# A change to a kernel

A Trainium2 kernel in raw Bass. Each change is traced through the code before it is run; then its result is given, and at the end why.

## The inputs

From the reference program:

~~~python
D_MODEL = 1024
BATCH = 1
SEQ = 256
DEPTH = 2
N_MIXERS = 2
N_POOL_LAYERS = (DEPTH + 1) // 2
N_MOBA_LAYERS = DEPTH // 2
POOL_WINDOWS = (2, 4, 8, 16)
N_POOL_GROUPS = len(POOL_WINDOWS)
POOL_GROUP = D_MODEL // N_POOL_GROUPS
HEAD_DIM = 64
N_HEADS = D_MODEL // HEAD_DIM
MOBA_BLOCK = 256
MOBA_TOPK = 3
Q_CHUNK = 128
NUM_BUCKETS = 32
MAX_DISTANCE = 1024
D_FF = 4 * D_MODEL
EPS = 1e-6
DEPTH_2 = 1
N_META = 16
GDN_HEADS = D_MODEL // 256
GDN_DK = 128
GDN_DV = 128
FOX_HEADS = D_MODEL // 128
FOX_DH = 64
D_MIX = GDN_HEADS * GDN_DV + FOX_HEADS * FOX_DH
CONV_K = 4
CHUNK = 64
BLOCK_Q = 128
D_FF_2 = -(-8 * D_MODEL // (3 * 256)) * 256
MASK_VALUE = -1e30
GDN_QKV = 2 * GDN_HEADS * GDN_DK + GDN_HEADS * GDN_DV
IN_SIZES = (GDN_HEADS * GDN_DK, GDN_HEADS * GDN_DK, GDN_HEADS * GDN_DV, GDN_HEADS * GDN_DV,
            GDN_HEADS, GDN_HEADS,
            FOX_HEADS * FOX_DH, FOX_HEADS * FOX_DH, FOX_HEADS * FOX_DH, FOX_HEADS)
D_IN = sum(IN_SIZES)
def setup_inputs(seed=0):
    out = dict(first_inputs(seed))
    for name, value in second_inputs(seed + 1).items():
        if name != "x":
            out[name + "_2"] = value
    return out
def setup_inputs(seed=0):
    import zlib
    import numpy as np
    out = dict(_drawn_inputs(seed))
    spreads = {}
    factors = {'norm_mix': 6.763,
     'norm_mlp': 3.533,
     'pool_scale': 3.283,
     'attn_norm_w_2': 3.532,
     'gdn_norm_w_2': 22.208,
     'ffn_norm_w_2': 12.621,
     'final_norm_w_2': 23.117,
     'fgate_b_2': 2.99}
    for name, (base, spread) in spreads.items():
        noise = np.random.default_rng([zlib.crc32(name.encode()), seed]).standard_normal(out[name].shape)
        drawn = base * np.exp(spread * noise) if base else spread * noise
        out[name] = __import__('jax').numpy.asarray(drawn.astype(out[name].dtype))
    for name, factor in factors.items():
        out[name] = (out[name] * factor).astype(out[name].dtype)
    return out
~~~

## The kernel

This version passes the check below. Parts that the changes do not touch are left out, as marked.

~~~python
import math
from contextlib import ExitStack
import numpy as np
import concourse.bass as bass
from concourse import mybir
F32 = mybir.dt.float32
F32R = mybir.dt.float32r
ALU = mybir.AluOpType
ACT = mybir.ActivationFunctionType
AX_X = mybir.AxisListType.X
P = 128
SEQ = 256
NM = SEQ // P
D = 1024
KD = D // P
META = 16
TT = META + SEQ
EPS = 1e-6
NEG = -1e30
R = 4
SLOT = 4096
# ... lines 22 to 25 left out
HEADS, DH = 16, 64
BUCKETS = 32
FH = 8
# ... lines 29 to 32 left out
N_POOL, N_MLP0, N_QKV, N_WO, N_MOD1, N_WO1, N_MLP1 = 4, 11, 41, 47, 48, 56, 57
MOD0_LOADS = [0, 1, 2, 3, 5, 6, 7, 8, 9, 10, 12, 13]
NMU, MUW = 8, 384
# ... lines 36 to 42 left out
def landed(n):
    s = slot_of(n)
    return s, 16 * len([i for i in range(n + 1) if slot_of(i) == s])
def build(nc, a, out):
    ctx = ExitStack()
    with ctx:
        def sb(name, shape, dt=F32):
            return ctx.enter_context(nc.sbuf_tensor(name, shape, dt))
        def sem(name):
            return ctx.enter_context(nc.semaphore(name))
        raw = sb("raw", [P, R, SLOT])
# ... lines 54 to 57 left out
        f_at = nc.sbuf_base
        hf = sb("hf", [P, KD, TT])
        H = sb("H", [P, KD, TT], F32R)
        L = sb("L", [P, KD, TT], F32R)
        gate = [sb(f"gate{i}", [P, D]) for i in range(2)]
        ident = sb("ident", [P, P])
        ones = sb("ones", [P, P])
        prow = sb("prow", [P, 2, P])
        pcol = sb("pcol", [P, 2, P])
# ... lines 67 to 83 left out
        ccol = sb("ccol", [P, 5, KD])
        modc = sb("modc", [P, 2, 48])
        mods = sb("mods", [P, 6, KD])
        stat = sb("stat", [P, 8, 4])
# ... lines 88 to 90 left out
        rsum = sb("rsum", [P, 32])
        rrec = sb("rrec", [P, 32])
# ... lines 93 to 95 left out
        def at(name, off_k, shape, dt=F32):
            n = int(np.prod(shape[1:]))
            w0 = int(off_k * 256)
            v = arena[0:shape[0], w0:w0 + n]
            if dt is not F32:
                v = v.bitcast(dt)
            if len(shape) == 3:
                v = v.rearrange("p (a b) -> p a b", a=shape[1])
            if len(shape) == 4:
                v = v.rearrange("p (a b c) -> p a b c", a=shape[1], b=shape[2])
            return v
        def fixed(base, name, off_k, shape):
            return nc.alloc_sbuf_tensor_at(name, shape, F32, offset=base + int(off_k * 1024))
        tok = at("tok", 0, [P, NM, D])
        act = at("act", 8, [P, 4, SEQ])
        relu = at("relu", 56, [P, 4, SEQ])
        zrow = sb("zrow", [1, P], mybir.dt.bfloat16)
# ... lines 113 to 131 stand in the diff
        yT = at("yT", 21.5, [P, 12, TT])
        fT = at("fT", 34.5, [P, 12, TT])
        zs = at("zs", 47.5, [P, NM, 512])
        masks = gate[0][:, :].rearrange("p (l c) -> p l c", l=8)
        ncT = at("ncT", 58, [FH, TT])
        cm0 = at("cm0", 8, [P, FH, META + P])
        cm1 = at("cm1", 12.75, [P, FH, TT])
        vt = fixed(f_at, "vt", 0, [P, NM, 512])
        vtm = fixed(f_at, "vtm", 4, [META, 512])
        t_f = fixed(f_at, "t_f", 6, [P, 2, 416])
        P_f = fixed(f_at, "P_f", 9.5, [P, 2, 416])
        PTa = at("PTa", 52, [P, 2, 384])
        PTb = at("PTb", 55.5, [META, 2, 256])
        rf = rsum
        k_t = fixed(f_at, "k_t", 4, [P, NM, GH, P])
        v_t = fixed(f_at, "v_t", 8, [P, NM, GH, P])
# ... lines 148 to 158 left out
        Kdm = fixed(w_at, "Kdm", 26, [META, GH, P])
        qsq = fixed(w_at, "qsq", 28, [P, NM, GH, P])
        DL = at("DL", 0, [P, NM, GH, P])
        E_ = at("E_", 4, [P, NM, GH, P])
        junk_o = fixed(f_at, "junk_o", 0, [P, NM * GH, P])
        Kd = at("Kd", 8, [P, NM, GH, P])
        R1 = at("R1", 12, [P, NM, GH, P])
        R2 = at("R2", 16, [P, NM, GH, P])
        QgT = at("QgT", 34.5, [P, NM, GH, P])
        Sst = at("Sst", 52, [P, GH, P])
        vn = at("vn", 54, [P, GH, P])
        um = at("um", 56, [META, GH, P])
        small = [at(f"small{i}", 58 + 0.25 * i, [P, GH, META]) for i in range(8)]
        Xm, dgm, TTm, Alm, Tm, DLm, Em, ATm = small
        ps = ctx.enter_context(nc.psum_tensor("ps", [P, 8, 512], F32))
# ... lines 174 to 181 stand in the diff
            r_done a_done th_done tl_done
            qkv_mm ev_act ev_dve s_mm t_set p_set pt_mm pt_ev o_mm o_ev rec_set out_st
            row_in xm_in sqm_done par2_in wsm_in mask_in made2 xp_done xnm_done mtr_done hfm_done
            sm_mm sm_set pj_mm pj_ev cv_ev vtm_ev on_sq ob_set conv silu_set tk_d tk_a nc_mm nc_set gs_mm gs_set bc_mm cm_raw cm_set
# ... lines 186 to 189 left out
        S = {n: sem(n) for n in NAMES.split()}
# ... lines 191 to 201 left out
        WIN_COLS = [0, 512, 1024, 1536, 2056, 2568, 3080]
        def before(n):
            return 16 * len([i for i in range(N_FFN) if slot_of(i) == n % R])
        def kview(s):
# ... lines 206 to 211 stand in the diff
            return sum(len(groups(i)) for i in range(1, lv)) + g
        block = ctx.enter_context(nc.Block())
        @block.sync
        def _(e):
            e.dma_start(prow[0:8, 1, :], a["c"].rearrange("b (r p) -> (b r) p", p=P)).then_inc(S["c_in"], 16)
            def load(slot, view, src):
                e.dma_start(view, src).then_inc(raw_in[slot], 16)
            def free_split(t):
                e.wait_ge(S["split_l"], 4 * t + 4)
            def load_mod0(u):
                n = MOD0_LOADS[u]
                if n >= R and n != 8:
                    e.wait_ge(S["mod_rd"], MOD0_LOADS.index(n - R) + 1)
                load(n % R, kview(n % R), wmod[0][:, :, 512 * u:512 * u + 512])
            load_mod0(0)
            e.dma_start(prow[0:96, 0, :], a["b_mod"].rearrange("l (r p) -> (l r) p", p=P)).then_inc(S["par_in"], 16)
            e.dma_start(prow[96:112, 0, :], a["norm_mix"].rearrange("l (r p) -> (l r) p", p=P)).then_inc(S["par_in"], 16)
            e.dma_start(prow[112:128, 0, :], a["norm_mlp"].rearrange("l (r p) -> (l r) p", p=P)).then_inc(S["par_in"], 16)
            e.dma_start(prow[8:16, 1, :], a["pool_scale"].rearrange("b (r p) -> (b r) p", p=P)).then_inc(S["par_in"], 16)
            e.dma_start(prow[16:24, 1, :], a["attn_norm_w_2"].rearrange("b (r p) -> (b r) p", p=P)).then_inc(S["par_in"], 16)
            e.dma_start(prow[24:32, 1, :], a["ffn_norm_w_2"].rearrange("b (r p) -> (b r) p", p=P)).then_inc(S["par_in"], 16)
            e.dma_start(prow[32:80, 1, :], a["conv_w_2"][0].rearrange("j (r p) -> (j r) p", p=P)).then_inc(S["par_in"], 16)
            e.dma_start(rb[0:BUCKETS, :], a["rel_bias"]).then_inc(S["rb_in"], 16)
            e.dma_start(oh[:, :], a["onehot"]).then_inc(S["oh_in"], 16)
            load_mod0(1)
            e.dma_start(x[:, :, :], a["x"][0].rearrange("(m p) d -> p m d", p=P)).then_inc(S["x_in"], 16)
            load_mod0(2)
            load_mod0(3)
            e.wait_ge(S["mod_rd"], 1)
# ... lines 241 to 245 left out
            e.wait_ge(S["mod_rd"], 7)
            load(N_MLP0 % R, kview(N_MLP0 % R), wup[0][:, :, 0:512])
            load_mod0(10)
            e.wait_ge(S["mod_rd"], 10)
# ... lines 250 to 255 left out
            with e.Fori(2, 8) as j:
# ... lines 257 to 260 left out
                for r in range(2):
                    e.wait_ge(S[("mod_acc", "mod_accb")[r]], (9, -1)[r] + j)
# ... lines 263 to 265 left out
            e.wait_ge(S["mod_accb"], 7)
            load(1, kview(1), wqkv[:, :, 0:512])
            e.wait_ge(S["mod_acc"], 17)
            load(0, kview(0), wqkv[:, :, 512:1024])
            for i in range(2, 7):
                free_split(T_QKV + (3 if i == 5 else i - 4))
                src = wqkv[:, :, 512 * i:512 * i + 512] if i < 6 else wo[:, :, 0:512]
                load(slot_of(N_QKV + i), kview(slot_of(N_QKV + i)), src)
            for u in range(NMU):
# ... lines 275 to 289 stand in the diff
                    s = (N_MLP1 + 1 + 2 * r) % R
                    load(s, kview(s), wup[1][:, :, bass.ds(512 * (2 * i + 1 + r), 512)])
                    free_split(T_MLP1 - 2 + 4 * i + 2 * r)
# ... lines 293 to 300 left out
            for i in range(9):
                if i == 0:
                    e.wait_ge(S["res_mul"], 12)
                    e.dma_start(gate[0][:, :], a["norm_final"].partition_broadcast(P)).then_inc(S["row_in"], 16)
                    e.wait_ge(S["t_set"], 2 * HEADS)
# ... lines 306 to 335 left out
            for m in range(NM):
                e.wait_ge(S["fin_set"], m + 1)
                e.dma_start(out[0, P * m:P * m + P, :], tok[:, m, :]).then_inc(S["out_st"], 16)
            e.wait_ge(S["out_st"], 16 * NM)
        @block.gpsimd
# ... lines 341 to 347 stand in the diff
            e.iota(inv16[:, :], [[1, 16]], base=1, channel_multiplier=0,
                   allow_small_or_imprecise_dtypes=True).then_inc(S["made"], 1)
            e.memset(zrow[:, :], 0.0).then_inc(S["made"], 1)
            e.memset(epsc[:, :], EPS).then_inc(S["made"], 1)
            e.wait_ge(S["made"], 6)
            e.memset(rb[BUCKETS:BUCKETS + 1, :], NEG).then_inc(S["made"], 1)
            e.wait_ge(S["f_sb"], 1)
            e.dma_start(scratch, ftab[:, :]).then_inc(S["f_out"], 16)
# ... lines 356 to 361 left out
            e.affine_select(out=wtri[:, :], in_=wtri[:, :], compare_op=ALU.is_ge, fill=0.0, base=-(META + P),
                            pattern=[[1, META + P + TT]], channel_multiplier=-1).then_inc(S["made2"], 1)
# ... lines 364 to 368 left out
            def residual():
                i = nres[0]
                nres[0] += 1
                for c in range(2):
                    e.wait_ge(S["res_mul"], 4 * i + c + 1)
                    e.tensor_tensor(x[:, 0, 512 * c:512 * c + 512], x[:, 0, 512 * c:512 * c + 512],
                                    tok[:, 0, 512 * c:512 * c + 512], ALU.add).then_inc(S["res_add"], 1)
            e.wait_ge(S["x_in"], 16)
# ... lines 377 to 385 left out
            e.wait_ge(S["f_out"], 16)
            e.dma_start(TB, bass.AP(tensor=scratch.tensor, offset=0, ap=[[1, P], [NDIST, HEADS], [1, SEQ]])
                        ).then_inc(S["tb_in"], 16)
            def gate_store(i, l, col, ready):
                e.wait_ge(S["mod_col"], ready)
                e.dma_start(gate_rows[i].rearrange("(r p) -> p r", p=P), modc[:, l, col:col + 8],
# ... lines 392 to 397 left out
            gate_store(0, 0, 40, 12)
            squares(3)
            gate_load(0, 1)
# ... lines 401 to 406 stand in the diff
            gate_load(2, 1)
            residual()
            with e.Fori(8, 16) as j:
                squares(j)
            residual()
            e.wait_ge(S["split_used"], 2 * T_WIN)
# ... lines 413 to 419 left out
            def bc(col, n, w):
                return col.unsqueeze(2).broadcast_to([n, GH, w])
            e.wait_ge(S["tk_d"], 8)
            e.wait_ge(S["split_used"], 2 * T_WIN + 2)
# ... lines 424 to 428 left out
            for i in range(2):
# ... lines 430 to 434 left out
                e.affine_select(out=cm1[:, hs, :], in_=cm1[:, hs, :], compare_op=ALU.is_ge, fill=NEG, base=META + P,
                                pattern=[[0, 4], [-1, TT]], channel_multiplier=1).then_inc(S["cm_set"], 1)
# ... lines 437 to 501 left out
        def _(e):
# ... lines 503 to 541 left out
            def to_hf(scale=None, shift=None):
                i = nfm[0]
                nfm[0] += 1
                for k in range(KD):
                    e.wait_ge(S["tr_done"], 4 * i + k // 2 + 1)
                    src = ps[:, 4 + k // 2, (k % 2) * SEQ:(k % 2 + 1) * SEQ]
                    if scale is None:
                        ins = e.activation(hf[:, k, META:TT], src, ACT.Copy)
                    elif shift is None:
                        ins = e.activation(hf[:, k, META:TT], src, ACT.Copy, scale=scale[:, k:k + 1])
                    else:
                        ins = e.activation(hf[:, k, META:TT], src, ACT.Identity,
                                           scale=scale[:, k:k + 1], bias=shift(k))
                    ins.then_inc(S["hf_done"], 1)
# ... lines 556 to 578 left out
            for g in range(4):
                e.wait_ge(S["pool_chain"], 4 + g + 1)
                e.activation(H[:, 2 * g:2 * g + 2, META:TT], hf[:, 2 * g:2 * g + 2, META:TT], ACT.Copy
                             ).then_inc(S["hs_h"], 1)
# ... lines 583 to 608 left out
            to_hf(mods[:, 2], lambda k: modc[:, 1, k:k + 1])
            split(T_QKV, *landed(N_QKV), cols=True, qs=(2, 3))
            for i in range(6):
# ... lines 612 to 615 left out
                if i < 4:
                    e.wait_ge(S["split_used"], 2 * (T_QKV + i) + 1)
                else:
                    e.wait_ge(S["qkv_mm"], i - 3)
                b = 2 * (i % 4)
                if i < 4:
# ... lines 622 to 628 stand in the diff
            for h in range(HEADS):
                for m in range(NM):
                    c0, w = ((256, 128), (0, 256))[m]
                    e.wait_ge(S["t_set"], 2 * h + m + 1)
# ... lines 633 to 643 stand in the diff
            e.wait_ge(S["mods_set"], 4)
            to_hf(mods[:, 3], lambda k: modc[:, 1, 24 + k:25 + k])
            split(T_MLP1, *landed(N_MLP1), cols=True, qs=(2, 3))
            for b in range(2):
# ... lines 648 to 658 left out
            e.activation(tokm, xm, ACT.Square, accum_out=stat[0:META, 0, NM:NM + 1]).then_inc(S["sqm_done"], 1)
            e.wait_ge(S["sqm_done"], 1)
            e.activation(stat[0:META, 1, NM:NM + 1], stat[0:META, 0, NM:NM + 1], ACT.Sqrt, scale=1.0 / D,
                         bias=epsc[0:META, :]).then_inc(S["sqm_done"], 1)
# ... lines 663 to 667 left out
            for i in range(7):
# ... lines 669 to 672 left out
                if i == 3:
# ... lines 674 to 680 left out
                    e.activation(tks[:, 3, :, :], tks[:, 2, :, :], ACT.Ln, bias=ones[:, 0:1]).then_inc(S["tk_a"], 1)
                    for m in range(NM):
                        e.wait_ge(*((S["pj_mm"], 7) if m == 0 else (S["split_used"], 2 * t + 2)))
                        e.activation(zs[:, m, :], ps[:, m, :], ACT.Copy).then_inc(S["pj_ev"], 1)
# ... lines 685 to 688 left out
                for c in range(4):
                    e.wait_ge(*((S["pj_mm"], pj + c // 2 + 1) if c % 2 == 0 else (S["split_used"], 2 * t + c // 2 + 1)))
                    if i == 0 and c == 0:
                        e.wait_ge(S["made2"], 7)
                    if i < 3:
                        blk = 4 * i + c
# ... lines 695 to 725 left out
            for h in range(FH + 1):
                if h < FH:
                    for m in range(NM):
                        c0, w = ((TT, META + P), (0, TT))[m]
# ... lines 730 to 732 left out
                        e.activation(P_f[:, h % 2, c0:c0 + w], t_f[:, h % 2, c0:c0 + w], ACT.Exp, scale=-1.0,
                                     bias=stat[:, 4 + m, h % 2:h % 2 + 1],
                                     accum_out=rf[:, FH * m + h:FH * m + h + 1]).then_inc(S["fp_set"], 1)
# ... lines 736 to 768 left out
            for m in range(NM):
                e.wait_ge(S["go_mm"], m + 1)
                for h in range(GH):
                    e.activation(junk_o[:, 4 * m + h, :], ps[:, m, P * h:P * h + P], ACT.Square,
                                 accum_out=onrm[:, 0, m, h:h + 1]).then_inc(S["on_sq"], 1)
# ... lines 774 to 819 left out
        def _(e):
            e.wait_ge(S["ptr"], 1)
            e.tensor_copy(ccol[:, 4, :], ps[:, 7, 256:264]).then_inc(S["cc_set"], 1)
            e.wait_ge(S["c_e"], 1)
            e.tensor_scalar(ccol[:, 2, :], ccol[:, 1, :], 1.0, None, ALU.add).then_inc(S["c_s"], 1)
            e.wait_ge(S["c_s"], 1)
            e.reciprocal(ccol[:, 3, :], ccol[:, 2, :]).then_inc(S["c_s"], 1)
            e.wait_ge(S["c_s"], 2)
            e.tensor_tensor(ccol[:, 0, :], ccol[:, 3, :], ccol[:, 4, :], ALU.mult).then_inc(S["c_s"], 1)
            e.wait_ge(S["cpad_z"], 1)
            e.wait_ge(S["c_s"], 3)
            e.tensor_copy(cpad[:, :, 0], ccol[:, 0, :]).then_inc(S["cpad_set"], 1)
            nch = [0]
            def mod_sum(u):
                n = MOD0_LOADS[u]
                e.wait_ge(raw_in[n % R], landed(n)[1])
                if u >= 2:
                    e.wait_ge(S["mod_mm"], u - 1)
                w, dst = kview(n % R), acc[:, u % 2, :]
                for k in range(KD):
                    if k == 0:
                        ins = e.tensor_scalar(dst, w[:, k, :], ccol[:, 0, k:k + 1], None, ALU.mult)
                    else:
                        e.wait_ge(S["mod_chain"], nch[0])
                        ins = e.scalar_tensor_tensor(out=dst, in0=w[:, k, :], scalar=ccol[:, 0, k:k + 1],
                                                     in1=dst, op0=ALU.mult, op1=ALU.add)
                    if k < KD - 1:
                        nch[0] += 1
                        ins.then_inc(S["mod_chain"], 1)
                    else:
                        ins.then_inc(S["mod_acc" if u < 11 else "mod_accb"], 1)
            def mod_cols(u0, u1):
                e.wait_ge(S["mod_mm"], u1)
                e.tensor_tensor(modc[:, 0, 4 * u0:4 * u1], ps[:, 2, 4 * u0:4 * u1], pcol[:, 0, 4 * u0:4 * u1], ALU.add
                                ).then_inc(S["mod_col"], u1 - u0)
            def mod_halves(j, r, ks):
                base = nch[0] + 14 * (j - 2)
                for k in ks:
                    for hb in range(2):
                        w, dst = kview(hb), acc[:, hb, 256 * r:256 * r + 256]
                        if k == 0:
                            e.wait_ge(raw_in[hb], 16 * (j + 3))
                            if hb == 0:
                                e.wait_ge(S["mod_mm"], 9 + j)
                            ins = e.tensor_scalar(dst, w[:, 0, 0:256], ccol[:, 0, 0:1], None, ALU.mult)
                        else:
                            e.wait_ge(S["mod_chain"], base + 2 * k - 1 + hb)
# ... lines 867 to 887 stand in the diff
                    dst, b = modc[:, 1, 4 * j - 8:4 * j - 4], pcol[:, 0, 48 + 4 * j - 8:48 + 4 * j - 4]
                else:
                    dst, b = modc[:, 1, bass.ds(4 * j - 8, 4)], pcol[:, 0, bass.ds(48 + 4 * j - 8, 4)]
                e.tensor_tensor(dst, ps[:, 6, 0:4], b, ALU.add).then_inc(S["mod_col"], 1)
            e.wait_ge(S["ptr"], 2)
            e.tensor_copy(pcol[:, 0, :], ps[:, 7, 0:P]).then_inc(S["pcopied"], 1)
            e.tensor_copy(pcol[:, 1, 0:80], ps[:, 7, P:P + 80]).then_inc(S["pcopied"], 1)
            e.wait_ge(S["made"], 7)
            e.reciprocal(inv16[:, :], inv16[:, :]).then_inc(S["c_s"], 1)
            Z0 = META - 8
            for w in range(2):
                e.memset(win[w][:, :, Z0:META], 0.0).then_inc(S["c_s"], 1)
            e.memset(hf[:, :, Z0:META], 0.0).then_inc(S["c_s"], 1)
            e.wait_ge(S["c_s"], 7)
            e.wait_ge(S["pcopied"], 2)
            def scale_cols(i, l, w, sec):
                e.scalar_tensor_tensor(out=mods[:, i, :], in0=modc[:, l, 8 * sec:8 * sec + 8], scalar=1.0,
                                       in1=pcol[:, 0, w:w + 8], op0=ALU.add, op1=ALU.mult).then_inc(S["mods_set"], 1)
            ngate = [0]
            def gate_diag(col):
                for k in range(KD):
                    e.tensor_scalar(diag[:, k, :], ident[:, :], col[:, k:k + 1], None, ALU.mult).then_inc(S["gate_diag"], 1)
# ... lines 910 to 916 left out
            def rstd(m):
# ... lines 918 to 920 left out
                e.reciprocal(stat[:, 2, m:m + 1], stat[:, 1, m:m + 1]).then_inc(S["rstd_done"], 1)
                e.wait_ge(S["rstd_done"], i + 1)
            def normalise_tile(m):
                rstd(m)
                e.tensor_scalar(tok[:, m, :], x[:, m, :], stat[:, 2, m:m + 1], None, ALU.mult).then_inc(S["xn_done"], 1)
            def normalise():
# ... lines 927 to 937 stand in the diff
                    e.tensor_tensor(L[:, s, c0:TT], hf[:, s, c0:TT], H[:, s, c0:TT].bitcast(F32), ALU.subtract
                                    ).then_inc(S["hs_l"], 1)
            def split(t, slot, cols=False, words=SLOT, qs=range(4)):
                pw = words // 4
                for q in qs:
                    e.wait_ge(S["split_h"], 4 * t + q + 1)
                    hb = q // 2
                    if cols:
                        src = raw[:, slot, 0:words].rearrange("p (k n) -> p k n", n=512)[
# ... lines 947 to 949 left out
                    else:
                        src = raw[:, slot, q * pw:(q + 1) * pw]
                        o, i1 = (w[:, hb, (q % 2) * pw:(q % 2 + 1) * pw] for w in (wl, wh))
                    e.tensor_tensor(o, src, i1.bitcast(F32), ALU.subtract).then_inc(S["split_l"], 1)
            nr = [0]
            def residual(g, made, done, b=0, then=None):
                i = nr[0]
                nr[0] += 1
                e.wait_ge(*made)
# ... lines 959 to 962 left out
                def add(c):
                    e.wait_ge(S["res_mul"], 4 * i + 3 + c)
                    e.tensor_tensor(x[:, 1, 512 * c:512 * c + 512], x[:, 1, 512 * c:512 * c + 512],
                                    tok[:, 1, 512 * c:512 * c + 512], ALU.add).then_inc(S["res_add1"], 1)
# ... lines 967 to 976 left out
            def mlp_low(it, buf):
                for b in range(2):
                    e.wait_ge(S["th_done"], 2 * it + b + 1)
                    e.wait_ge(S["a_done"], 2 * it + b + 1)
                    e.tensor_tensor(aTl[buf][:, 2 * b:2 * b + 2, :], act[:, 2 * b:2 * b + 2, :],
                                    aTh[buf][:, 2 * b:2 * b + 2, :].bitcast(F32), ALU.subtract).then_inc(S["tl_done"], 1)
# ... lines 983 to 1000 left out
            for g in range(4):
                w = 2 ** (g + 1)
                sums, ks = win[g % 2], slice(2 * g, 2 * g + 2)
# ... lines 1004 to 1016 left out
            e.tensor_tensor(mods[:, 4, :], modc[:, 0, 16:24], pcol[:, 1, 8:16], ALU.mult).then_inc(S["pg_set"], 1)
# ... lines 1018 to 1036 left out
            e.wait_ge(S["mod_mm"], 12)
            e.tensor_tensor(modc[:, 0, 40:48], ps[:, 6, 0:8], pcol[:, 0, 40:48], ALU.add).then_inc(S["mod_col"], 2)
# ... lines 1039 to 1064 left out
            nch[0] += 14 * 6
            mod_cols1(7)
            e.wait_ge(S["mod_col"], 18)
# ... lines 1068 to 1070 left out
            split_h()
            split(T_QKV, landed(N_QKV)[0], cols=True, qs=(2, 3))
            for i in range(6):
                split(T_QKV + i + 1, landed(N_QKV + i + 1)[0], cols=(i < 3), qs=(0, 1))
                e.wait_ge(S["split_used"], 2 * (T_QKV + i) + 2)
                b = 2 * (i % 4) + 1
                if i < 4:
# ... lines 1078 to 1084 stand in the diff
                (s0, n0), (s1, n1) = v.ap
                return bass.AP(tensor=v.tensor, offset=v.offset + s1 * (n1 - 1), ap=[[s0, n0], [-s1, n1]])
            def scores(h):
                for m in range(NM):
                    c0, w = ((256, 128), (0, 256))[m]
# ... lines 1090 to 1096 stand in the diff
            def evac(h):
                e.wait_ge(S["pt_mm"], h + 1)
# ... lines 1099 to 1129 stand in the diff
            split_h()
            split(T_MLP1, landed(N_MLP1)[0], cols=True, qs=(2, 3))
            split(T_MLP1 + 1, landed(N_MLP1 + 1)[0], cols=True)
            mlp_low(8, 0)
# ... lines 1134 to 1149 left out
            e.reciprocal(stat[0:META, 2, NM:NM + 1], stat[0:META, 1, NM:NM + 1]).then_inc(S["sqm_done"], 1)
# ... lines 1151 to 1154 left out
            e.tensor_scalar(tokm, xm, stat[0:META, 2, NM:NM + 1], None, ALU.mult).then_inc(S["xnm_done"], 1)
            e.wait_ge(S["mtr_done"], 1)
            e.tensor_tensor(hf[:, :, 0:META], ps[:, 3, 0:KD * META].rearrange("p (k t) -> p k t", k=KD),
                            pcol[:, 1, 16:24].unsqueeze(2).broadcast_to([P, KD, META]), ALU.mult).then_inc(S["hfm_done"], 1)
# ... lines 1159 to 1161 left out
            def conv(i):
                for j in (2, 1, 0):
                    for c in range(4):
                        blk = 4 * i + c
                        if j == 2:
                            e.wait_ge(S["pj_ev"], blk + 1)
                        else:
                            e.wait_ge(S["conv"], 12 * i + 4 * (1 - j) + c + 1)
                        e.scalar_tensor_tensor(out=yT[:, blk, :], in0=gT[:, blk, j:j + TT],
                                               scalar=pcol[:, 1, 32 + 12 * j + blk:33 + 12 * j + blk],
                                               in1=yT[:, blk, :], op0=ALU.mult, op1=ALU.add).then_inc(S["conv"], 1)
            def gate_decays():
                e.wait_ge(S["tk_a"], 2)
                e.tensor_scalar(eb[:, 1], eb[:, 0], 1.0, None, ALU.add).then_inc(S["tk_d"], 1)
# ... lines 1176 to 1230 left out
            def key_factors():
                for s in range(3):
                    n, src = (META, dgm[0:META]) if s == 0 else (P, Al[:, s - 1])
                    e.wait_ge(S["dg_p"], s + 1)
                    e.tensor_reduce(nrm[0:n, 0, 1, s, :], src, AX_X, ALU.add).then_inc(S["kn_set"], 1)
                e.wait_ge(S["kn_set"], 3)
                e.tensor_scalar(nrm[:, 2, 1], nrm[:, 0, 1], EPS, None, ALU.add).then_inc(S["f_set"], 1)
                e.wait_ge(S["f_set"], 1)
                e.reciprocal(nrm[:, 2, 0], nrm[:, 2, 1]).then_inc(S["f_set"], 1)
# ... lines 1240 to 1244 left out
            def first_inverse():
                for g in range(3):
                    e.wait_ge(S["al_p"], g + 1)
                    if g < 2:
                        e.tensor_tensor(TT_[:, g], ident[:, :].unsqueeze(1).broadcast_to([P, GH, P]), Al[:, g],
                                        ALU.subtract).then_inc(S["t0_set"], 1)
                    else:
                        e.tensor_tensor(TTm[0:META], ident[0:META, 0:META].unsqueeze(1).broadcast_to([META, GH, META]),
                                        Alm[0:META], ALU.subtract).then_inc(S["t0_set"], 1)
            decayed(AT, 0)
            for h in range(FH + 2):
# ... lines 1256 to 1261 left out
                if h < FH:
                    e.wait_ge(S["fs_mm"], h + 1)
                    e.wait_ge(S["cm_set"], 2 if h < 4 else 4)
                    for m in range(NM):
                        c0, w = ((TT, META + P), (0, TT))[m]
                        if h >= 2:
                            e.wait_ge(S["fp_set"], 2 * (h - 2) + m + 1)
                        e.tensor_tensor_reduce(out=t_f[:, h % 2, c0:c0 + w], in0=ps[:, 4 + h % 2, c0:c0 + w],
                                               in1=(cm0, cm1)[m][:, h, :], scale=-float(DH) ** -0.5, scalar=3e38,
                                               op0=ALU.add, op1=ALU.min,
                                               accum_out=stat[:, 4 + m, h % 2:h % 2 + 1]).then_inc(S["ft_set"], 1)
# ... lines 1273 to 1276 left out
                        e.tensor_copy(vt[:, m, :], ps[:, 6 + m, :]).then_inc(S["vt_ev"], 1)
                if h == 2:
                    key_factors()
                if h == 7:
# ... lines 1281 to 1287 stand in the diff
                                ps[:, m, :].rearrange("p (h d) -> p h d", h=FH),
                                rrec[:, FH * m:FH * m + FH].unsqueeze(2).broadcast_to([P, FH, DH]), ALU.mult
                                ).then_inc(S["fo_ev"], 1)
            for m in range(NM):
                e.wait_ge(S["gt_mm"], m + 1)
                e.tensor_copy(k_t[:, m], hv(2 + m)).then_inc(S["gt_d"], 1)
            for lv in range(1, 7):
                for g in groups(lv):
                    e.wait_ge(S["z_mm"], count(lv, g) + 1)
                    if g < 2:
                        last = e.tensor_tensor(TT_[:, g], TT_[:, g], hv(6 + g), ALU.subtract)
                        if lv < 6:
                            last = e.tensor_tensor(T_[:, g], T_[:, g], hv(3 + g), ALU.subtract)
# ... lines 1301 to 1306 left out
            e.tensor_scalar(coef[:, 3, 1:3, :], ps[:, 3, 0:8].rearrange("p (m h) -> p m h", m=NM), EPS, EPS * P,
                            ALU.add, ALU.mult).then_inc(S["q_set"], 1)
# ... lines 1309 to 1311 left out
            def out_bias(m):
                e.wait_ge(S["on_sq"], 5 * m + 4)
                e.scalar_tensor_tensor(out=onrm[:, 1, m, :], in0=onrm[:, 0, m, :], scalar=1.0 / P, in1=coef[:, 3, 1 + m, :],
                                       op0=ALU.mult, op1=ALU.add).then_inc(S["ob_set"], 1)
# ... lines 1316 to 1318 left out
            for m in range(NM):
                e.wait_ge(S["ws_mm"], m + 1)
                e.wait_ge(S["u_ev"], m + 2)
                e.tensor_tensor(vn, u[:, m], hv(6), ALU.subtract).then_inc(S["vn_set"], 1)
# ... lines 1323 to 1394 left out
        def _(e):
# ... lines 1396 to 1415 left out
            def mod_mm(u):
# ... lines 1417 to 1429 left out
            def feature_major(ready, free=()):
                for s, v in free:
                    e.wait_ge(s, v)
                for m in range(NM):
                    e.wait_ge(*ready[m])
                    for k in range(KD):
                        ins = e.transpose(ps[:, 4 + k // 2, (k % 2) * SEQ + P * m:(k % 2) * SEQ + P * m + P],
                                          tok[:, m, P * k:P * k + P], ident[:, :])
                        if m == 1 and k % 2:
                            ins.then_inc(S["tr_done"], 1)
# ... lines 1440 to 1593 left out
            ins.then_inc(S["mod_mm"], 2)
            down(1, 1, T_MLP0 + 4)
            def mods_layer1(j, r):
                e.wait_ge(S["mod_acc"], 10 + j)
                e.wait_ge(S["mod_accb"], j)
                e.wait_ge(S["mod_col"], 10 + j)
# ... lines 1600 to 1602 left out
                ins.then_inc(S["mod_mm"], 1)
# ... lines 1604 to 1614 left out
            e.wait_ge(S["mod_col"], 18)
# ... lines 1616 to 1618 left out
            for i in range(6):
                t = T_QKV + i
                b = 2 * (i % 4)
                if i >= 4:
                    e.wait_ge(S["ev_act"], i - 3)
                    e.wait_ge(S["ev_dve"], i - 3)
                for hb in range(2):
                    half(t, hb)
                    if i < 4:
                        w = [q[:, hb, :].rearrange("p (k n) -> p k n", k=KD) for q in (wh, wl)]
                        for c in range(2):
                            for k in range(KD):
                                parts(k)
                                for n, (xa, wb) in enumerate(PASSES):
                                    ins = e.matmul(ps[:, b + hb, SEQ * c:SEQ * c + SEQ], w[wb][:, k, P * c:P * c + P],
                                                   (H, L)[xa][:, k, META:TT], start=(k == 0 and n == 0),
                                                   stop=(k == KD - 1 and n == 2))
                    else:
                        ins = rows_half(hb, b, "qkv_mm")
                    ins.then_inc(S["split_used"], 1)
            e.wait_ge(S["ev_act"], 6)
# ... lines 1640 to 1692 stand in the diff
            up(8, T_MLP1)
            with e.Fori(0, 3) as i:
                for r in range(2):
                    up(9 + 2 * i + r, T_MLP1 + 1 + 4 * i + 2 * r)
# ... lines 1697 to 1700 left out
            feature_major(xn_ready())
            e.wait_ge(S["xnm_done"], 1)
            e.wait_ge(S["res_mul"], 16)
            for k in range(KD):
                ins = e.transpose(ps[:, 3, META * k:META * k + META], tokm[:, P * k:P * k + P], ident[0:META, 0:META])
# ... lines 1706 to 1798 left out
            def fox_scores(h):
                blk = h // 2
# ... lines 1801 to 2020 left out
~~~

## The check

Each version is built for the chip and then run in the instruction-level simulator with its race detector on. The run must end, and the outputs must be finite and agree with the reference within bounds. A version can fail by a data race, a semaphore race, a deadlock, NaN or inf, wrong values, a read of memory that it has not written, or a refusal by the build. The simulator fills memory that was never written with NaN and refuses most reads of bytes that still belong to an earlier tile. The race detector takes semaphore waits and drains, with what follows from them, as order. Queue order serves between TensorE's matmuls and transposes, except in the row-tile case below; on another engine it does not order a compute instruction's write after an earlier compute instruction's read, whatever the distance. It also counts as data races, when nothing orders them, two engines on one PSUM bank and 32-partition quadrant, reads included; two matmuls from different row tiles of one tiling mode into one bank and quadrant; and two Pool instructions in which different Q7 cores both read or both write the same 16 partitions, the cores being counted from each operand's start partition. A wait on an engine's compute instruction covers its earlier compute instructions. Most reads of SBUF or PSUM bytes last written under another tensor's name are refused, padding included.

## Change 1, to the kernel above

~~~diff
--- before.py
+++ after.py
@@ -113,19 +113,20 @@
         aTh = [nc.alloc_sbuf_tensor_at(f"aTh{i}", [P, 4, SEQ], F32R, offset=arena_at + (12 + 8 * i) * 1024) for i in range(2)]
         aTl = [nc.alloc_sbuf_tensor_at(f"aTl{i}", [P, 4, SEQ], F32R, offset=arena_at + (16 + 8 * i) * 1024) for i in range(2)]
         acc = at("acc", 48, [P, 2, 512])
-        accu = fixed(f_at, "accu", 0, [P, NMU, MUW])
         win = [at("win0", 8, [P, KD, TT]), at("win1", 17, [P, KD, TT])]
         TB = at("TB", 28, [P, HEADS, SEQ])
         diag = at("diag", 52, [P, KD, P])
-        cpad = at("cpad", 26, [P, KD, 32])
+        cpad = sb("cpad", [P, KD, 32])
         oh = at("oh", 44, [BUCKETS + 1, NDIST])
         ftab = at("ftab", 46, [HEADS, NDIST])
         qT = at("qT", 44, [P, KD, SEQ])
         kT = at("kT", 52, [P, KD, SEQ])
-        v_tok = at("v_tok", 8, [P, NM, D])
-        t_sc = at("t_sc", 16, [P, 4, 384])
-        P_sc = at("P_sc", 22, [P, 2, 384])
-        PT_sc = at("PT_sc", 25, [P, 2, 384])
+        vq = [at(f"vq{m}", 6 * m, [P, HEADS // 2, 192]) for m in range(NM)]
+        t_sc = at("t_sc", 12, [P, 4, 384])
+        P_sc = at("P_sc", 18, [P, 2, 384])
+        PT_sc = at("PT_sc", 21, [P, 2, 384])
+        orec = at("orec", 24, [P, SEQ])
+        acc1 = at("acc1", 25, [P, 2, MUW])
         xm = at("xm", 28, [META, D])
         tokm = at("tokm", 32, [META, D])
         gT = at("gT", 8, [P, 12, TT + 3])
@@ -174,8 +175,8 @@
         scratch = nc.dram_tensor("bias_rows", [HEADS, NDIST], F32).ap()
         gate_rows = nc.dram_tensor("gate_rows", [3, D], F32).ap()
         raw_in = [sem(f"raw_in{i}") for i in range(R)]
-        NAMES = """x_in c_in cc_set mod_accb mod_accu pg_set par_in rb_in oh_in f_out tb_in made ptr pcopied c_e c_s
-            cpad_z cpad_set mod_rd mod_chain mod_acc mod_mm mod_col split_h split_l split_used
+        NAMES = """x_in c_in cc_set mod_accb pg_set par_in rb_in oh_in f_out tb_in made ptr pcopied c_e c_s
+            cpad_z cpad_set vq_set mod1_row mod1_acc mod_rd mod_chain mod_acc mod_mm mod_col split_h split_l split_used
             gate_diag gate_mm gate_set gate_out gate_in mods_set f_mm f_sb
             sq_done rstd_done xn_done tr_done hf_done hs_h hs_l sc_chain
             pool_chain  res_mul res_add res_add1  y_done
@@ -206,6 +207,8 @@
             return raw[:, s, :].rearrange("p (k n) -> p k n", k=KD)
         def dview(s):
             return raw[:, s, :].rearrange("p (k n) -> p k n", k=4)
+        def v_pairs(m, c):
+            return vq[m][:, 4 * c:4 * c + 4, :].rearrange("p c (j d) -> p c j d", j=3)[:, :, 0:3:2, :]
         def groups(lv):
             return range(3) if lv <= 3 else range(2)
         def count(lv, g):
@@ -275,15 +278,15 @@
                 if u < R:
                     free_split(T_QKV + 3 + u)
                 else:
-                    e.wait_ge(S["mod_accu"], u - R + 1)
+                    e.wait_ge(S["mod1_row"], u - R + 1)
                 s = (N_MOD1 + u) % R
                 load(s, raw[:, s, 0:KD * MUW].rearrange("p (k n) -> p k n", k=KD),
                      wmod[1][:, :, 3 * D + MUW * u:3 * D + MUW * u + MUW])
-            e.wait_ge(S["mod_accu"], 5)
+            e.wait_ge(S["mod1_row"], 5)
             load(N_WO1 % R, kview(N_WO1 % R), wo[:, :, 512:1024])
-            e.wait_ge(S["mod_accu"], 6)
+            e.wait_ge(S["mod1_row"], 6)
             load(1, kview(1), wup[1][:, :, 0:512])
-            e.wait_ge(S["mod_accu"], NMU)
+            e.wait_ge(S["mod1_row"], NMU)
             with e.Fori(0, 3) as i:
                 for r in range(2):
                     free_split(T_MLP1 - 3 + 4 * i + 2 * r)
@@ -341,7 +344,7 @@
         def _(e):
             e.memset(ident[:, :], 0.0).then_inc(S["made"], 1)
             e.memset(ones[:, :], 1.0).then_inc(S["made"], 1)
-            e.memset(cpad, 0.0).then_inc(S["cpad_z"], 1)
+            e.memset(cpad[:, :, :], 0.0).then_inc(S["cpad_z"], 1)
             e.wait_ge(S["made"], 2)
             e.affine_select(out=ident[:, :], in_=ident[:, :], compare_op=ALU.not_equal, fill=1.0, base=0,
                             pattern=[[-1, P]], channel_multiplier=1).then_inc(S["made"], 1)
@@ -401,6 +404,9 @@
             with e.Fori(4, 8) as j:
                 squares(j)
             residual()
+            e.wait_ge(S["qkv_mm"], 1)
+            for m in range(NM):
+                e.memset(vq[m][:, :, 64:128], 1.0).then_inc(S["vq_set"], 1)
             gate_store(1, 1, 16, 18)
             gate_load(1, 0)
             gate_store(2, 1, 40, 19)
@@ -622,7 +628,7 @@
                     dst = (qT, kT)[i // 2][:, 4 * (i % 2):4 * (i % 2) + 2, :]
                     e.activation(dst, ps[:, b, :].rearrange("p (k t) -> p k t", k=2), ACT.Copy).then_inc(S["ev_act"], 1)
                 else:
-                    e.activation(v_tok[:, 0, 512 * (i - 4):512 * (i - 3)], ps[:, b, :], ACT.Copy).then_inc(S["ev_act"], 1)
+                    e.activation(v_pairs(0, i - 4), ps[:, b, :].rearrange("p (c j d) -> p c j d", c=4, j=2), ACT.Copy).then_inc(S["ev_act"], 1)
                 if i < 4:
                     next_half(0)
                 next_half(1)
@@ -633,11 +639,13 @@
                     if h >= 2 and m == 0:
                         e.wait_ge(S["pt_mm"], h - 1)
                     e.activation(P_sc[:, h % 2, c0:c0 + w], t_sc[:, h % 4, c0:c0 + w], ACT.Exp, scale=-1.0,
-                                 bias=stat[:, 4 + m, h % 4:h % 4 + 1],
-                                 accum_out=rsum[:, (h // 4) * 8 + m * 4 + h % 4:(h // 4) * 8 + m * 4 + h % 4 + 1]
-                                 ).then_inc(S["p_set"], 1)
-            e.wait_ge(S["mod_mm"], 19)
-            to_hf()
+                                 bias=stat[:, 4 + m, h % 4:h % 4 + 1]).then_inc(S["p_set"], 1)
+                if h % 2:
+                    r = h // 2
+                    e.wait_ge(S["mod1_row"], r + 1)
+                    if r >= 2:
+                        e.wait_ge(S["mod_mm"], 18 + r - 1)
+                    e.activation(acc1[:, r % 2, :], ps[:, 7, 0:MUW], ACT.Copy).then_inc(S["mod1_acc"], 1)
             split(T_WO + 1, *landed(N_WO1))
             stats(3)
             split(T_MLP1, *landed(N_MLP1), cols=True, qs=(0, 1))
@@ -867,21 +875,6 @@
                             ins = e.scalar_tensor_tensor(out=dst, in0=w[:, k, 0:256], scalar=ccol[:, 0, k:k + 1],
                                                          in1=dst, op0=ALU.mult, op1=ALU.add)
                         ins.then_inc(S["mod_chain"] if k < KD - 1 else S[("mod_acc", "mod_accb")[hb]], 1)
-            def mod_unit(u, ks):
-                w = raw[:, (N_MOD1 + u) % R, 0:KD * MUW].rearrange("p (k n) -> p k n", k=KD)
-                for k in ks:
-                    if k == 0:
-                        e.wait_ge(raw_in[(N_MOD1 + u) % R], landed(N_MOD1 + u)[1])
-                        ins = e.tensor_scalar(accu[:, u, :], w[:, 0, :], ccol[:, 0, 0:1], None, ALU.mult)
-                    else:
-                        e.wait_ge(S["mod_chain"], nch[0])
-                        ins = e.scalar_tensor_tensor(out=accu[:, u, :], in0=w[:, k, :], scalar=ccol[:, 0, k:k + 1],
-                                                     in1=accu[:, u, :], op0=ALU.mult, op1=ALU.add)
-                    if k < KD - 1:
-                        nch[0] += 1
-                        ins.then_inc(S["mod_chain"], 1)
-                    else:
-                        ins.then_inc(S["mod_accu"], 1)
             def mod_cols1(j):
                 e.wait_ge(S["mod_mm"], 11 + j)
                 if isinstance(j, int):
@@ -927,11 +920,12 @@
                 for m in range(NM):
                     normalise_tile(m)
             nhf = [0]
+            direct = [0]
             def split_h(c0=META):
                 i = nhf[0]
                 nhf[0] += 1
                 for b in range(4):
-                    e.wait_ge(S["hf_done"], 8 * i + 2 * b + 2)
+                    e.wait_ge(S["hf_done"], 8 * (i - direct[0]) + 2 * b + 2)
                     s = slice(2 * b, 2 * b + 2)
                     e.tensor_copy(H[:, s, c0:TT], hf[:, s, c0:TT]).then_inc(S["hs_h"], 1)
                     e.wait_ge(S["hs_h"], 4 * i + b + 1)
@@ -1078,7 +1072,7 @@
                     dst = (qT, kT)[i // 2][:, 4 * (i % 2) + 2:4 * (i % 2) + 4, :]
                     e.tensor_copy(dst, ps[:, b, :].rearrange("p (k t) -> p k t", k=2)).then_inc(S["ev_dve"], 1)
                 else:
-                    e.tensor_copy(v_tok[:, 1, 512 * (i - 4):512 * (i - 3)], ps[:, b, :]).then_inc(S["ev_dve"], 1)
+                    e.tensor_copy(v_pairs(1, i - 4), ps[:, b, :].rearrange("p (c j d) -> p c j d", c=4, j=2)).then_inc(S["ev_dve"], 1)
                 split(T_QKV + i + 1, landed(N_QKV + i + 1)[0], cols=(i < 3), qs=(2, 3))
             e.wait_ge(S["tb_in"], 16)
             def backwards(v):
@@ -1090,7 +1084,7 @@
                     e.wait_ge(S["s_mm"], h + 1)
                     if h >= 4:
                         e.wait_ge(S["p_set"], 2 * (h - 4) + m + 1)
-                    e.tensor_tensor_reduce(out=t_sc[:, h % 4, c0:c0 + w], in0=ps[:, 4 + h % 4, c0:c0 + w],
+                    e.tensor_tensor_reduce(out=t_sc[:, h % 4, c0:c0 + w], in0=ps[:, 4 + h % 3, c0:c0 + w],
                                            in1=backwards(TB[:, h, 0:w]), scale=-float(DH) ** -0.5, scalar=3e38,
                                            op0=ALU.add, op1=ALU.min,
                                            accum_out=stat[:, 4 + m, h % 4:h % 4 + 1]).then_inc(S["t_set"], 1)
@@ -1099,31 +1093,34 @@
                 if h >= 2:
                     e.wait_ge(S["o_mm"], h - 1)
                 e.tensor_copy(PT_sc[:, h % 2, :], ps[:, 2 + h % 2, 0:384]).then_inc(S["pt_ev"], 1)
-            def norm_o(g):
-                e.wait_ge(S["p_set"], 8 * g + 8)
-                e.reciprocal(rrec[:, 8 * g:8 * g + 8], rsum[:, 8 * g:8 * g + 8]).then_inc(S["rec_set"], 1)
+            wo0 = 4 * nhf[0]
+            nhf[0] += 1
+            direct[0] += 1
+            def output(g):
+                lo, hi = (slice(0, DH), slice(DH, P)) if g % 2 == 0 else (slice(DH, P), slice(0, DH))
+                e.wait_ge(S["o_mm"], g + 1)
+                e.reciprocal(orec[lo, :], ps[hi, g % 2, 0:SEQ]).then_inc(S["rec_set"], 1)
                 e.wait_ge(S["rec_set"], g + 1)
-                e.wait_ge(S["o_mm"], 4 * g + 4)
-                e.tensor_tensor(tok[:, :, 256 * g:256 * g + 256].rearrange("p m (h d) -> p m h d", h=4),
-                                ps[:, g % 2, :].rearrange("p (m h d) -> p m h d", m=2, h=4),
-                                rrec[:, 8 * g:8 * g + 8].rearrange("p (m h) -> p m h", m=2).unsqueeze(3)
-                                .broadcast_to([P, 2, 4, DH]), ALU.mult).then_inc(S["o_ev"], 1)
+                e.tensor_tensor(hf[lo, g // 2, META:TT], ps[lo, g % 2, 0:SEQ], orec[lo, :], ALU.mult).then_inc(S["o_ev"], 1)
+                if g % 4 == 3:
+                    s = slice(g // 2 - 1, g // 2 + 1)
+                    e.wait_ge(S["o_ev"], g + 1)
+                    e.tensor_copy(H[:, s, META:TT], hf[:, s, META:TT]).then_inc(S["hs_h"], 1)
+                    e.wait_ge(S["hs_h"], wo0 + g // 4 + 1)
+                    e.tensor_tensor(L[:, s, META:TT], hf[:, s, META:TT], H[:, s, META:TT].bitcast(F32), ALU.subtract
+                                    ).then_inc(S["hs_l"], 1)
             e.wait_ge(S["split_used"], 2 * T_WO)
             for h in range(HEADS + 3):
                 if 2 <= h < HEADS + 2:
                     evac(h - 2)
                 if h < HEADS:
                     scores(h)
-                    mod_unit(h // 2, range(4 * (h % 2), 4 * (h % 2) + 4))
-                if h >= 6 and (h - 6) % 4 == 0:
-                    norm_o((h - 6) // 4)
-            e.wait_ge(S["mod_mm"], 19)
-            e.tensor_tensor(modc[:, 1, 24:48], ps[:, 4, 0:24], pcol[:, 0, 72:96], ALU.add).then_inc(S["mod_col"], 1)
+                if h >= 3:
+                    output(h - 3)
+            e.wait_ge(S["mod_mm"], 18 + NMU)
+            e.tensor_tensor(modc[:, 1, 24:48], ps[:, 7, MUW:MUW + 24], pcol[:, 0, 72:96], ALU.add).then_inc(S["mod_col"], 1)
             e.wait_ge(S["mod_col"], 19)
             scale_cols(3, 1, 120, 4)
-            e.wait_ge(S["s_mm"], HEADS)
-            e.wait_ge(S["o_ev"], 4)
-            split_h()
             split(T_WO + 1, landed(N_WO + 1)[0])
             residual(0, (S["gate_in"], 32), [(y, 6), (y, 7), (used, 2 * T_WO + 2), (used, 2 * T_WO + 4)], then=normalise_tile)
             split(T_MLP1, landed(N_MLP1)[0], cols=True, qs=(0, 1))
@@ -1281,7 +1278,7 @@
                     first_inverse()
             e.wait_ge(S["fp_set"], 2 * FH)
             e.reciprocal(rrec[:, 0:2 * FH], rf[:, 0:2 * FH]).then_inc(S["rec_set"], 1)
-            e.wait_ge(S["rec_set"], 5)
+            e.wait_ge(S["rec_set"], HEADS + 1)
             e.wait_ge(S["fo_mm"], FH)
             for m in range(NM):
                 e.tensor_tensor(tok[:, m, 512:1024].rearrange("p (h d) -> p h d", h=FH),
@@ -1640,53 +1637,61 @@
             e.wait_ge(S["ev_dve"], 6)
             def scores(h):
                 blk = h // 2
-                if h >= 4:
-                    e.wait_ge(S["t_set"], 2 * (h - 3) + 2)
+                if h >= 2:
+                    e.wait_ge(S["t_set"], 2 * (h - 2) + 2)
                 for d in range(2):
                     r = slice(DH * d, DH * d + DH)
-                    e.matmul(ps[:, 4 + (h + d) % 4, 0:SEQ], qT[r, blk, P:SEQ], kT[r, blk, :], start=True, stop=True)
+                    e.matmul(ps[:, 4 + (h + d) % 3, 0:SEQ], qT[r, blk, P:SEQ], kT[r, blk, :], start=True, stop=True)
                 for d in range(2):
                     r = slice(DH * d, DH * d + DH)
-                    ins = e.matmul(ps[:, 4 + (h + d) % 4, SEQ:SEQ + P], qT[r, blk, 0:P], kT[r, blk, 0:P],
+                    ins = e.matmul(ps[:, 4 + (h + d) % 3, SEQ:SEQ + P], qT[r, blk, 0:P], kT[r, blk, 0:P],
                                    start=True, stop=True)
                 ins.then_inc(S["s_mm"], 2)
-            def unit_sum(u):
-                e.wait_ge(S["t_set"], 2 * 12 + 2)
-                e.wait_ge(S["mod_accu"], u + 1)
-                for c in range(3 * u, 3 * u + 3):
-                    ins = e.matmul(ps[:, 4, c:c + 1], accu[:, u, P * (c % 3):P * (c % 3) + P], ones[:, 0:1],
+            def mod1_rows(u):
+                e.wait_ge(raw_in[(N_MOD1 + u) % R], landed(N_MOD1 + u)[1])
+                w = raw[:, (N_MOD1 + u) % R, 0:KD * MUW].rearrange("p (k n) -> p k n", k=KD)
+                for k in range(KD):
+                    g = 32 * (k % 4)
+                    ins = e.matmul(ps[g:g + 32, 7, 0:MUW], cpad[:, k, :], w[:, k, :], start=(k < 4), stop=(k >= 4))
+                ins.then_inc(S["mod1_row"], 1)
+            def mod1_sums(u):
+                e.wait_ge(S["mod1_acc"], u + 1)
+                for c in range(3):
+                    ins = e.matmul(ps[:, 7, MUW + 3 * u + c:MUW + 3 * u + c + 1], acc1[:, u % 2, P * c:P * c + P], ones[:, 0:1],
                                    start=True, stop=True)
-                return ins
+                ins.then_inc(S["mod_mm"], 1)
+            e.wait_ge(S["vq_set"], 2)
             scores(0)
             for h in range(HEADS + 2):
-                if h % 2 == 0 and h + 2 < HEADS:
-                    scores(h + 2)
-                for u in {HEADS - 2: (0, 1), HEADS - 1: (2, 3), HEADS: (4, 5), HEADS + 1: (6,)}.get(h, ()):
-                    unit_sum(u)
                 g = h - 1
                 if 0 <= g < HEADS:
                     e.wait_ge(S["p_set"], 2 * g + 2)
                     if g >= 2:
                         e.wait_ge(S["pt_ev"], g - 1)
-                    for c in range(3):
-                        ins = e.transpose(ps[:, 2 + g % 2, P * c:P * c + P], P_sc[:, g % 2, P * c:P * c + P], ident[:, :])
+                    for c, c0 in enumerate((SEQ, 0, P)):
+                        ins = e.transpose(ps[:, 2 + g % 2, P * c:P * c + P], P_sc[:, g % 2, c0:c0 + P], ident[:, :])
                     ins.then_inc(S["pt_mm"], 1)
+                if h % 2 == 0 and h < HEADS:
+                    if h >= 2:
+                        mod1_sums(h // 2 - 1)
+                    mod1_rows(h // 2)
                 g = h - 2
                 if g >= 0:
                     e.wait_ge(S["pt_ev"], g + 1)
-                    if g >= 8 and g % 4 == 0:
-                        e.wait_ge(S["o_ev"], g // 4 - 1)
-                    o = ps[:, (g // 4) % 2, :].rearrange("p (m h d) -> p m h d", m=2, h=4)
-                    vv = v_tok[:, :, DH * g:DH * g + DH]
-                    e.matmul(o[:, 0, g % 4, :], PT_sc[:, g % 2, 256:384], vv[:, 0, :], start=True, stop=True)
-                    e.matmul(o[:, 1, g % 4, :], PT_sc[:, g % 2, 0:128], vv[:, 0, :], start=True, stop=False)
-                    e.matmul(o[:, 1, g % 4, :], PT_sc[:, g % 2, 128:256], vv[:, 1, :], start=False, stop=True
+                    if g >= 2:
+                        e.wait_ge(S["o_ev"], g - 1)
+                    c = slice(DH * (g % 2), DH * (g % 2) + P)
+                    o = ps[:, g % 2, :]
+                    e.matmul(o[:, 0:SEQ], vq[0][:, g // 2, c], PT_sc[:, g % 2, 0:SEQ], start=True, stop=False)
+                    e.matmul(o[:, P:SEQ], vq[1][:, g // 2, c], PT_sc[:, g % 2, SEQ:384], start=False, stop=True
                              ).then_inc(S["o_mm"], 1)
-            unit_sum(NMU - 1).then_inc(S["mod_mm"], 1)
-            e.wait_ge(S["mod_col"], 19)
-            feature_major([(S["o_ev"], 4)] * 2)
+                if h % 2 == 0 and h + 2 < HEADS:
+                    scores(h + 2)
+            mod1_sums(NMU - 1)
+            e.wait_ge(S["o_ev"], HEADS)
             fresh[0] = 12
             wo_out(T_WO)
+            e.wait_ge(S["mod_col"], 19)
             feature_major(xn_ready())
             open_y(S["res_mul"], 12)
             fresh[0] = 16
~~~

### Trace

1. The hunks in order.
 - Arena: `accu` goes; `cpad` becomes its own tensor; `v_tok` becomes `vq[0..1]` at 0 and 6 K; `t_sc` 12, `P_sc` 18, `PT_sc` 21, `orec` 24, `acc1` 25 K.
 - Semaphores: `mod_accu` goes; `vq_set`, `mod1_row`, `mod1_acc` come.
 - `v_pairs` is added. Sync waits `mod1_row` in place of `mod_accu`.
 - Pool: `cpad` memset is respelled; `vq` ones are written after `qkv_mm` >= 1.
 - ACT: v evacuation through `v_pairs`; `accum_out` dropped; bank 7 copied to `acc1`; `to_hf()` removed.
 - DVE: `mod_unit` removed; `direct` offset in `split_h`; score banks `4 + h % 3`; `output(g)` writes hf, H, L; `mod_col` 19 is made from bank 7; `rec_set` wait becomes `HEADS + 1`.
 - PE: score banks by 3, `mod1_rows`, `mod1_sums`, transposed output product, `feature_major` removed.

2. Arena ranges in KiB. `vq[m]` is 8*192*4 = 6144 B: 0-6 and 6-12. `t_sc` 4*384*4 = 6 K: 12-18. `P_sc` 3 K: 18-21. `PT_sc` 21-24. `orec` 24-25. `acc1` 2*384*4 = 3 K: 25-28. `TB` starts at 28. Nothing overlaps. `cpad` adds 8*32*4 = 1024 B per partition; `accu` was an alias. Growth is small, and the total cannot be formed.

3. `vq` covers 0-12, where `tok` (0-8) and `act` (8-12) lived. Does the ones memset race with tok readers? It waits `qkv_mm` >= 1. That increment comes from `rows_half` at i = 4 on PE, after the layer's `feature_major` transposes read tok, and QKV matmuls 0-3. PE order covers the tok reads. Pool's own tok reads in `residual()` precede on Pool, and the DVE normalise that rewrote tok came after `res_add`; the PE waited for that. `act` readers (`mlp_low`) feed the earlier down products, which PE also waited for. The ordering follows through PE.

4. ACT and DVE writes to `vq`: cols 0:64 and 128:192 of each 192 group via `[:, :, 0:3:2, :]`; Pool writes 64:128. The bytes are disjoint. PE waits `vq_set` 2, `ev_act` 6 and `ev_dve` 6 before use. `v_pairs(m, c)` takes pairs 4c..4c+3, shape [P,4,2,64], matching ps viewed as c=4, j=2. Head g = 2*pair + j has its columns at 192*pair + 128*j, correct.
 Pool must reach that memset: it follows the second `residual()` before `gate_store(1, 1, 16, 18)`. Does QKV need anything from Pool that comes later? PE's wait for `mod_col` 18 is before the QKV loop and comes from DVE. The gate rows are used for residuals after attention. No cycle follows.

5. Stationary slice: `c = slice(64*(g%2), +128)`. Even g: v | ones, so output partitions 0-63 are o, 64-127 are the sum. Odd g: ones | v, so partitions 64-127 are o. `output` takes lo = 0:64 for even, hi = 64:128; odd swapped. `reciprocal(orec[lo], ps[hi])` crosses partitions with one input, starting at 64 and written at 0; 64 partitions at start 64 or 0. One input and one output may start at different quadrants, as the vector page's held model assumes. The product has in0 in PSUM and in1 `orec[lo]` in SBUF, both at lo. Only one SBUF input. Legal.

6. Transposes: c order (SEQ, 0, P). `P_sc` columns 256:384 hold query block m = 0 over keys 0-127; columns 0:256 hold m = 1. So `PT_sc` 0:128 is keys 0-127 by queries 0-127; 128:256 keys 0-127 by queries 128-255; 256:384 keys 128-255 by queries 128-255. First matmul N=256 with vq[0], second into o[P:SEQ] with vq[1]. The start flag clears the whole bank, then the second accumulates on columns 128-255, correct. Softmax sum now comes from the ones columns. In m=0 `scores` gives ps cols 256:384 with q 0:P, matching.

7. Score banks: 4 + h%3 gives 4, 5, 6. `scores(h)` for even h writes heads h and h+1: h=0 banks 4,5; h=2 banks 6,4; h=4 banks 5,6. Reuse: heads h and h+1 replace h-3 and h-2. Wait `t_set >= 2*(h-2)+2` means heads up to h-2 complete. Correct. Row tiles d=0 (rows 0-63) and d=1 (64-127) go to banks (h+d)%3, distinct in each pair. Second pair d=0 into bank A after the first pair d=1 into bank B, then d=1 first pair to B and second d=0 to A: different banks. Same bank is always the same row tile within a call. Across calls: bank 4 row tile 0 (h=0), then row tile 1 (head 3), separated by the DVE wait.

8. Bank 7, `mod1_rows`: four column tiles g = 0,32,64,96, full K=128 rows. `start=(k<4)` opens each quadrant, k >= 4 adds. `cpad` column 0 is `ccol[:, 0, :]`, the other 31 zeros, so row g of each quadrant holds a partial and the others are zero; `acc1` sum over partitions with `ones` gives the total. fp32 operands as before. `start` on bank 7 columns 0:384 clears bits over the whole bank, while earlier single sums in columns 384+ are complete, data kept. `mod1_sums` writes with `start=True`, columns MUW + 3u + c up to 384+23 = 407 < 512. The bits it clears belong to finished groups.

9. Bank 7 hazards. ACT reads bank 7 after `mod1_row >= r+1`. PE writes next: `mod1_sums(h//2 - 1)` waits `mod1_acc >= u+1`, so ACT's read is complete before sums write. At h=2: sums(0) waits mod1_acc 1, then rows(1). Last: sums(7) after rows(7) waits mod1_acc 8. Does another engine touch bank 7 between? DVE reads it only after `mod_mm >= 26`. No overlap.

10. `mod_mm` counts. Old target 19; before attention it stands at 18 (`mod_cols1(7)` waits 11+7). Eight sums give 26 = 18+NMU. ACT at r>=2 waits `mod_mm >= 18+r-1`: sums(r-2) done gives 18+r-1. Correct, guarding `acc1[r%2]`. Do later users of `mod_mm` or `mod_chain` exist in left-out lines? Printed later code shows none.

11. Is there a deadlock among ACT, PE, DVE? ACT at h=1 end waits `mod1_row` 1, produced by PE at iteration h=0 before anything blocked. At r=1 (after head 3) needs rows(1) in PE iteration 2, after transposes of g=1 (p_set 4, `pt_ev` not needed) and sums(0), which needs mod1_acc 1, issued by ACT after head 1. Present. General: rows(r) at PE iteration 2r needs p_set of head 2r-1, available before ACT's mod1_acc r. PE iteration 2r: transpose g=2r-1 needs pt_ev 2r-2, evac(2r-3), DVE step 2r-1. ACT head 2r+1 needs t_set from DVE step 2r+1.
 DVE step h: evac(h-2), scores(h), output(h-3). scores(h) needs s_mm h+1: head h pair issued by PE in iteration h-2 (even h) after output product g=h-4, sums and rows. evac(h-2) needs transpose g = h-2 at PE iteration h-1. For odd h = 3: evac(1) needs PE iteration 2, which needs `sums(0)` only after its transpose. Step 4: evac(2) at PE iteration 3; that follows PE iteration 2's `scores(4)`, which waits t_set 2*2+2=6, heads 0-2, DVE step 2 done; and product g=0 needs pt_ev 1, step 2. sums(0) needs ACT after head 1. Fine. Iteration 4: transpose g=3 needs p_set 8 (step 3), pt_ev 2 (step 3); sums(1) needs mod1_acc 2, ACT after head 3 with rows(1); product g=2 needs pt_ev 3 (step 4) and o_ev 1 (output(0), step 3); scores(6) needs t_set 10, head 4, step 4. DVE step 4 needs evac(2) at iteration 3 and s_mm 5 at iteration 2: fine. output(1) at step 4 needs product g=1, iteration 3, fine. Step 5 needs evac(3), iteration 4 before its product. scores(5) needs s_mm 6, iteration 2. output(2) needs product 2, iteration 4, needs pt_ev 3: fine.
 Loads: rows(u) needs the load of unit u; unit u>=4 waits `mod1_row >= u-3`, already reached. Units 0-3 wait splits before attention.

12. Are hf, H and L safe to write in `output`? The region `f_at` formerly held `accu`, which is now gone. Before the loop DVE waits `split_used >= 2*T_WO`, so every QKV read of H and L is finished. Head g lands on block g//2, partitions 64*(g%2), columns META:TT, the feature-major form of the wo product. At g = 3, 7, 11, 15 the copy and subtract take blocks 0:2, 2:4, 4:6, 6:8, after `o_ev >= g+1` and `hs_h >= wo0 + g//4 + 1`, giving four increments as one `split_h` did. The later `split_h` has i one greater and subtracts `direct[0]` = 1 from the `hf_done` target, matching ACT's dropped `to_hf()`; PE's dropped `feature_major` keeps `tr_done` in step.

13. `orec[lo]` at g+2 is rewritten after the read at g, both on DVE, where queue order does not cover this. `o_mm >= g+3` comes from a product that waited `o_ev >= g+1`, so it is ordered. `PT_sc` rewrite by evac(h) waits `o_mm >= h-1`, and `P_sc` rewrite waits `pt_mm >= h-1`; both target the right slot of two. The o bank g%2 is rewritten after `o_ev >= g-1`, which is output(g-2).

14. After attention, `wo_out` starts after `o_ev` 16, which implies `pt_ev` 16, so banks 0-3 are free. `feature_major(xn_ready())` writes bank 7 after `mod_col` 19, DVE's read of it. Residual writes to `tok` over `vq` wait for wo products that follow all `vq` reads on PE.
 Raw slots: WO1 is slot 0 (unit 4, `mod1_row` 5), MLP1 slot 1 (unit 5, 6), the rest wait 8. Correct.
 `rec_set` reaches 16 in `output`, so HEADS+1 = 17 is the fox reciprocal. Left-out lines might use `o_ev` or `rec_set`; nothing printed does.

15. `cpad` now outlives the arena reuse: at 26 K it would have met `aTl[1]` (24-28 K) and the new `acc1`; as its own tensor its zeros and column 0 survive to `mod1_rows`.

16. Weighing. The riskiest new access is bank 7, shared by column-tiled rows, ACT's copy and the sums; `mod1_acc >= u+1` before each sum and `mod_mm >= 18 + NMU` before DVE's read close it. The cross-half reciprocal has a single input and is legal. No fault is found; the forecast is a pass, with some doubt left for unseen waits and space.

Verdict before the run: it passes the check (chance of passing: 84 in 100).

### Result

The version passed the check. It also gave the right result on a Trainium2 chip.

## Why change 1 passed

A near version failed with a data race:

~~~text
PsumBankConflict: PSUM bank conflict (core 0): PE WRITE(ps) and the earlier DVE READ(ps) both use PSUM bank 0, partitions 64-95, and nothing orders them: the earlier instruction is DVE instruction #440 and engine PE is only synchronized with DVE instructions through #439.
Prior Instruction I-2745 : DVE Reciprocal wait:S[o_mm]>=15 out=[dt.float32@arena_set+6144:[[15360, 64], [1, 256]]] in=[dt.float32@ps_set+262144:[[4096, 64], [1, 256]]]  update:S[rec_set]++1
[cut]
~~~

From that version to this one:

~~~diff
--- before.py
+++ after.py
@@ -1689,4 +1689,5 @@
                     scores(h + 2)
             mod1_sums(NMU - 1)
+            e.wait_ge(S["o_ev"], HEADS)
             fresh[0] = 12
             wo_out(T_WO)
~~~

The easiest place to break is the handover of banks 0 and 1 after the last head. `output(g)` reads bank `g % 2` on DVE: first `e.reciprocal(orec[lo, :], ps[hi, g % 2, 0:SEQ])`, then the product from `ps[lo, ...]`. Inside the loop the PE waits `e.wait_ge(S["o_ev"], g - 1)` before product g. At g = 15 that is 14, so it covers `output(13)` but not `output(14)` or `output(15)`.

`e.wait_ge(S["o_ev"], HEADS)` before `wo_out(T_WO)` covers both. The near version lacks exactly that line. Its message names the Reciprocal with `wait:S[o_mm]>=15`, which is g = 14: bank 0, 64 partitions read. The PE write is to bank 0, partitions 64-95, and the PE is ordered only through #439, one instruction before #440. The PE instruction is not named; it is likely the first output matmul of `wo_out`, whose body is left out.

Before the change, `feature_major([(S["o_ev"], 4)] * 2)` made the PE wait for the last `norm_o`. The change removed that call and its wait. The deciding rule, two engines on one PSUM bank and quadrant need an order, is in the message, the check and the Trainium skill's PSUM page, which reports hardware error and wrong data for such overlap.

The trace in hindsight. The forecast was right. Step 14 decided it: `wo_out` starts after `o_ev` 16, so banks 0-3 are free. Step 16 ranked bank 7 as the riskiest access, whereas the near run broke at bank 0, which step 14 had closed without naming `output(14)` and `output(15)` as the only uncovered reads. Step 2 left the space total unformed and steps 10 and 14 left unseen users of `mod_mm`, `o_ev` and `rec_set` open; the passing run settles these for this build. The chip run gave right results too, the cross-half reciprocal of step 5 included.

To carry over. When a change removes a PE stage that carried the wait on another engine's last PSUM reads, check which reads the in-loop wait leaves uncovered at its final trip, here two heads, and that a wait for the full count stands before the next PE write to those banks.
